# A change to a kernel

A Trainium2 kernel in raw Bass. Each change is traced through the code before it is run; then its result is given, and at the end why.

## The inputs

From the reference program:

~~~python
D_MODEL = 1024
BATCH = 1
SEQ = 512
DEPTH = 1
DEC_BATCH = 8
DEC_SEQ = 8
PAST_LEN = 4096
PAGE_SIZE = 128
POOL_WIDTH = D_MODEL
POOL_WINDOWS = (2, 4, 8, 16)
POOL_GROUPS = len(POOL_WINDOWS)
POOL_GROUP_DIM = POOL_WIDTH // POOL_GROUPS
POOL_BUF = max(POOL_WINDOWS) - 1
LRU_WIDTH = D_MODEL
LRU_HEADS = 8
LRU_HEAD_DIM = LRU_WIDTH // LRU_HEADS
CONV_WIDTH = 4
LRU_C = 8.0
N_BRANCH = 2
IN_WIDTH = POOL_WIDTH + 2 * LRU_WIDTH + N_BRANCH * D_MODEL
PEER_HEADS = 8
PEER_NKEYS = 128
PEER_EXPERTS = PEER_NKEYS * PEER_NKEYS
PEER_TOPK = 16
PEER_DKEY = 256
PEER_DHALF = PEER_DKEY // 2
PEER_BLOCK = 256
NORM_EPS = 1e-6
F32 = jnp.float32
kernel_name = "hybrid_pool_rglru_peer_adaln_step"
~~~

The reference program's inputs, by name, type and shape:

~~~text
x_prompt: float32 [1, 512, 1024]
x_sample: float32 [8, 8, 1024]
c_prompt: float32 [1, 1024]
c_sample: float32 [8, 1024]
state_pool: float32 [1, 8, 15, 1024]
state_conv: float32 [1, 8, 3, 1024]
state_lru: float32 [1, 8, 1024]
norm1: float32 [1, 1024]
norm2: float32 [1, 1024]
w_ada: float32 [1, 1024, 6144]
b_ada: float32 [1, 6144]
w_in: float32 [1, 1024, 5120]
b_gate: float32 [1, 2048]
pool_mix: float32 [1, 4, 256, 256]
pool_scale: float32 [1, 1024]
conv_w: float32 [1, 4, 1024]
conv_b: float32 [1, 1024]
w_rg: float32 [1, 8, 128, 128]
b_rg: float32 [1, 1024]
w_ig: float32 [1, 8, 128, 128]
b_ig: float32 [1, 1024]
lru_lambda: float32 [1, 1024]
w_branch_a: float32 [1, 1024, 1024]
w_branch_b: float32 [1, 1024, 1024]
w_out: float32 [1, 1024, 1024]
w_q: float32 [1, 1024, 2048]
sub_keys: float32 [1, 8, 2, 128, 128]
expert_u: float32 [1, 16384, 1024]
expert_v: float32 [1, 16384, 1024]
final_norm: float32 [1024]
~~~

## The kernel

This version passes the check below. Parts that the changes do not touch are left out, as marked.

~~~python
from contextlib import ExitStack
import concourse.bass as bass
from concourse import mybir
P = 128
D = 1024
KT = D // P
SEQ, SB, ST = 512, 8, 8
NS = SB * ST
NR = SB + 1
WINDOWS = (2, 4, 8, 16)
PB = max(WINDOWS) - 1
CW = 4
CB = CW - 1
HEADS, NKEYS, TOPK = 8, 128, 16
SLOTS = HEADS * TOPK
EPS = 1e-6
LOWEST = -3.0e38
GROUP_P = (128, 384)
GROUP_S = (NS, 0)
N_MAX = max(GROUP_P)
TILES = 5
# ... lines 22 to 28 stand in the diff
ALU, ACT, AX = mybir.AluOpType, mybir.ActivationFunctionType, mybir.AxisListType
PER = {"ada": 24, "modT": 1, "ss1": 1, "xb": 8, "rgig": 16, "yb": 8, "u": 8, "mix": 8, "mg": 16, "bb": 8,
       "ba": 8, "out": 8, "ss2": 1, "q": 16, "tok": 4, "score": 4, "g2": 2}
COLS = {"xb": 4, "u": 0, "yb": 8, "mg": 12, "bb": 0, "ba": 0, "out": 0, "q": 0}
def dense_units(g):
    units = [("norm", g, 0)]
    units += [("xb", g, b) for b in range(4)] + [("yb", g, 0), ("rgig", g, 0), ("yb", g, 1), ("yb", g, 2), ("yb", g, 3)]
    units += [("lru", g, 0)] + [("u", g, b) for b in range(4)]
    units += [("mg", g, b) for b in range(2)] + [("mix", g, 0)] + [("mg", g, b) for b in range(2, 8)]
    units += [(k, g, b) for k in ("ba", "bb", "out") for b in range(4)]
    units += [("norm", g, 1)] + [("q", g, b) for b in range(8)]
# ... lines 40 to 57 stand in the diff
    if kind == "ada":
        return [("ada", 0, i) for i in range(24)] + [("modT", 0, 0)]
    if kind == "norm":
        return [(("ss1", "ss2")[b], g, 0)]
    if kind in COLS:
        return [(kind, g, 2 * b), (kind, g, 2 * b + 1)]
    if kind in ("rgig", "mix"):
# ... lines 65 to 72 stand in the diff
PRODUCTS = [p for unit in SCHEDULE for p in products_of(unit)]
NUMBER = {p: n for n, p in enumerate(PRODUCTS)}
def nth(product):
    kind, g, i = product
    return g * PER[kind] + i + 1
def weight_blocks():
    blocks = []
    for unit in SCHEDULE:
        kind, g, b = unit
        if kind == "ada":
# ... lines 83 to 90 stand in the diff
def trunk(nc, A):
    ctx = ExitStack()
    with ctx:
        def sb(name, shape, dt=F32):
            return ctx.enter_context(nc.sbuf_tensor("t_" + name, shape, dt))
        def sem(name):
            return ctx.enter_context(nc.semaphore(name))
        CEXT = KT * (N_MAX + CB)
        UEXT = KT * (N_MAX + PB)
        NB = KT * N_MAX
# ... lines 101 to 108 left out
        def cols(name, g):
            n = GROUP_S[g] + GROUP_P[g]
            return region(name, KT * n).rearrange("p (k n) -> p k n", k=KT)
# ... lines 112 to 115 left out
        v_rows = sb("v_rows", [P, NV, D])
# ... lines 117 to 120 left out
        ident = sb("ident", [P, P])
        ident2 = sb("ident2", [P, NS])
        select = sb("select", [NR, 2, P])
        inv_count = sb("inv_count", [P, len(WINDOWS), 16])
        iota16 = sb("iota16", [P, 16])
# ... lines 126 to 136 left out
        pool_tail = sb("pool_tail", [P, KT, PB])
# ... lines 138 to 140 left out
        idx0 = sb("idx0", [P, 2, SLOTS], U32)
        gsm0 = sb("gsm0", [P, 2, SLOTS])
        step_idx = sb("step_idx", [P, 2, TOPK], U32)
# ... lines 144 to 150 stand in the diff
        state = tok0[:, 0:2, :].rearrange("p a d -> p (a d)")
        state_pool = state[:, 0:KT * SB * PB].rearrange("p (k b t) -> p k b t", k=KT, b=SB)
        s1 = KT * SB * PB
# ... lines 154 to 159 left out
        choice = region("pool", 12 * SLOTS).rearrange("p (a s) -> p a s", s=SLOTS)
        top_i = choice[:, 0:2, :].bitcast(U32).rearrange("p a (h k) -> p (a h) k", k=TOPK)
        best_j = choice[:, 2, :].bitcast(U32).rearrange("p (h k) -> p h k", k=TOPK)
        part_u = choice[:, 3:5, :].bitcast(U32)
        exps = choice[:, 5, :]
        def idx_of(t):
            return idx0[:, t, :] if t < 2 else choice[:, 4 + t, :].bitcast(U32)
        def gsm_of(t):
            return gsm0[:, t, :] if t < 2 else choice[:, 7 + t, :]
# ... lines 169 to 174 left out
        const_in, c_in, bias_in, norm_in, x_in, state_in = (sem(x) for x in (
            "const_in", "c_in", "bias_in", "norm_in", "x_in", "state_in"))
        weight_in = [sem(f"weight_in{i}") for i in range(NW)]
        ready = {k: sem(f"{k}_ready") for k in PER}
# ... lines 179 to 192 stand in the diff
        def sizes(g):
            return GROUP_S[g], GROUP_P[g], GROUP_S[g] + GROUP_P[g]
        def conv_ext(g):
            s, p, n = sizes(g)
            w = (s // ST) * (ST + CB) + p + CB
            rows = region("conv", KT * w).rearrange("p (k w) -> p k w", k=KT)
            smp = rows[:, :, 0:w - p - CB].rearrange("p k (b t) -> p k b t", t=ST + CB) if s else None
            return smp, rows[:, :, w - p - CB:w]
        def pool_ext(g):
            s, p, n = sizes(g)
            w = (s // ST) * (ST + PB) + p + PB
            rows = region("pool", KT * w).rearrange("p (k w) -> p k w", k=KT)
            smp = rows[:, :, 0:w - p - PB].rearrange("p k (b t) -> p k b t", t=ST + PB) if s else None
            return rows, smp, rows[:, :, w - p - PB:w]
        def queries(g):
            n = sizes(g)[2] + GROUP_S[g]
# ... lines 209 to 214 stand in the diff
            sp.dma_start(c_t[:, :, :], A["c_t"]).then_inc(c_in, 16)
            sp.dma_start(b_ada, A["b_ada"].broadcast_to([NR, 6 * D])).then_inc(bias_in, 16)
            def load_weights(n):
                unit, _ = BLOCKS[n]
                kind, g, b = unit
                if n >= NW:
                    last = BLOCKS[n - NW][1]
                    sp.wait_ge(ready[last[0]], nth(last))
                slot = weights[:, n % NW, :]
                if kind == "rgig":
                    dst = slot.rearrange("p (a h n) -> p a h n", a=2, h=HEADS)
# ... lines 226 to 233 stand in the diff
                else:
                    name = {"ada": "w_ada", "bb": "w_branch_b", "ba": "w_branch_a", "out": "w_out", "q": "w_q"}.get(kind, "w_in")
                    c = (COLS.get(kind, 0) + b) * WB
                    src = A[name][:, :, c:c + WB]
                    dst = slot.rearrange("p (k n) -> p k n", k=KT)
                sp.dma_start(dst, src).then_inc(weight_in[n % NW], 16)
            for n in range(len(BLOCKS)):
                load_weights(n)
                if n == 2:
                    sp.dma_start(cols("x", 0), A["x_t0"]).then_inc(x_in, 16)
# ... lines 244 to 258 left out
        def _(pool):
# ... lines 260 to 262 left out
            def fetch_step(t, i, par, number):
                nc.gpsimd.tensor_copy(step_idx[:, par, :], idx_of(t)[:, bass.ds(i * TOPK, TOPK)]).then_inc(idx_copied, 1)
                pool.wait_ge(idx_copied, number + 1)
                for rows, slots, free, landed, table in ((u_rows, NU, u_free, u_in, A["expert_u"]),
                                                         (v_rows, NV, v_free, v_in, A["expert_v"])):
                    for k in range(TOPK):
                        pool.wait_ge(free, 1)
                        pool.sem_inc(free, -1)
                        pool.indirect_dma_start(
                            out=rows[:, k % slots, :], out_offset=None, in_=table,
# ... lines 273 to 287 stand in the diff
            def begin(product):
                n = NUMBER[product]
                assert n == done[0]
                done[0] += 1
                if n >= NBANK:
                    old = PRODUCTS[n - NBANK]
                    pe.wait_ge(taken[old[0]], nth(old))
                return banks[n % NBANK]
            def block_of(unit):
                n = BLOCK_NO[unit]
                seen = sum(16 * (1 + (u[0] == "rgig")) for m, (u, _) in enumerate(BLOCKS[:n + 1]) if m % NW == n % NW)
                pe.wait_ge(weight_in[n % NW], seen)
                return weights[:, n % NW, :]
# ... lines 301 to 370 left out
            def token_rows(t):
                g = int(t >= 2)
                for i in range(4):
# ... lines 374 to 380 left out
                    for j in range(4):
                        k = 4 * (i % 2) + j
                        if t:
                            lo = first_col(t, NS)
                            tile = src[:, k, lo:lo + P]
                        else:
# ... lines 387 to 403 stand in the diff
            def open_sum(t, first):
                m = rows_of(t)
                if first:
                    pe.wait_ge(norm_in, 16)
                    if t:
                        pe.wait_ge(v_read, t)
                for j in range(2):
# ... lines 411 to 423 stand in the diff
                elif kind == "norm":
                    norm(g, b)
                elif kind in COLS:
                    columns(kind, g, b)
                elif kind == "rgig":
                    lru_gates(g)
                elif kind == "mix":
# ... lines 431 to 446 stand in the diff
                        bank = begin(("g2", g, i))
                        pe.wait_ge(taken["ada"], 24)
                        finish(nc.tensor.matmul(bank[:, 0:512], select[:, int(g > 0), :], g2_rows[:, i * 512:(i + 1) * 512], start=True, stop=True), ("g2", g, i))
        @block.scalar
        def _(act):
            for dst, name in ((vecs, "vecs"), (ident, "ident"), (ident2, "ident2"), (select, "select"), (inv_count, "inv_count"), (iota16, "iota16")):
                act.dma_start(dst[:], A[name]).then_inc(const_in, 16)
# ... lines 454 to 458 left out
            def linked(ins):
                ins.then_inc(act_self, 1)
                selfs[0] += 1
                act.wait_ge(act_self, selfs[0])
            def take(product):
                act.wait_ge(ready[product[0]], nth(product))
                return banks[NUMBER[product] % NBANK]
            def norm(g, which):
                s, p, n = sizes(g)
                x, h, sq = cols("x", g), cols("h", g), cols("pool", g)
# ... lines 469 to 475 stand in the diff
                act.wait_ge(ms_done, 2 * g + which + 1)
                nc.scalar.activation(rstd[:, 0:n], ms[:, 0:n], ACT.Sqrt).then_inc(std_done, 1)
                act.wait_ge(coef_done, 1)
# ... lines 479 to 482 left out
            def columns(kind, g, b):
                s, p, n = sizes(g)
                for c in (2 * b, 2 * b + 1):
# ... lines 486 to 489 left out
                    if kind == "xb":
                        smp, prm = conv_ext(g)
                        if c == 0 and g:
                            act.wait_ge(taken["bb"], nth(("bb", g - 1, 7)))
                        if s:
                            nc.scalar.activation(smp[:, c, :, CB:], bank[:, 0:NS].rearrange("p (b t) -> p b t", b=SB), ACT.Copy)
# ... lines 496 to 503 stand in the diff
                    elif kind == "yb":
                        nc.scalar.activation(cols("gy", g)[:, c, :], bank[:, 0:n], ACT.Gelu_apprx_tanh).then_inc(taken[kind], 1)
                    elif kind == "mg":
                        if c == 0:
                            act.wait_ge(scan_done, g + 1)
                        if c == 8:
                            act.wait_ge(pooled_done, 4 * (g + 1))
                        dst = cols(("conv", "gb")[c // 8], g)[:, c % 8, :]
                        nc.scalar.activation(dst, bank[:, 0:n], ACT.Sigmoid, bias=vec(("b_gate_a", "b_gate_b")[c // 8])[:, c % 8:c % 8 + 1]).then_inc(taken[kind], 1)
                    elif kind == "q":
# ... lines 514 to 517 left out
                        nc.scalar.activation(q[:, c, at:], bank[:, 0:n], ACT.Copy).then_inc(taken[kind], 1)
            def lru_gates(g):
                n = sizes(g)[2]
                for c in range(KT):
                    for a, (dst, bias) in enumerate((("conv", "b_rg"), ("i", "b_ig"))):
                        bank = take(("rgig", g, 2 * c + a))
                        nc.scalar.activation(cols(dst, g)[:, c, :], bank[:, 0:n], ACT.Sigmoid, bias=vec(bias)[:, c:c + 1]).then_inc(taken["rgig"], 1)
            def lru(g):
                r = cols("conv", g)
# ... lines 527 to 534 stand in the diff
                for c in range(KT):
                    bank = take(("mix", g, c))
                    if c == 0 and g == 0:
                        pass
                    nc.scalar.activation(z[:, c, :], bank[:, 0:n], ACT.Copy, scale=vec("pool_scale")[:, c:c + 1]).then_inc(taken["mix"], 1)
            def token_rows(t):
                for i in range(4):
                    bank = take(("tok", t, i))
                    if i == 0 and t == 0:
                        act.wait_ge(scan_done, 1)
                        act.wait_ge(pooled_done, 4)
                        act.wait_ge(out_done, 16 * 3)
                    if i == 0 and t == 2:
                        act.wait_ge(taken["ba"], nth(("ba", 1, 7)))
# ... lines 549 to 567 stand in the diff
                act.wait_ge(v_tile, t + 1)
                nc.scalar.activation(y, v_sum[0:m, :], ACT.Copy).then_inc(v_read, 1)
# ... lines 570 to 572 left out
                nc.scalar.activation(fin[0:m, 2:3], fin[0:m, 1:2], ACT.Sqrt).then_inc(ystd, 1)
            for kind, g, b in SCHEDULE:
# ... lines 575 to 579 left out
                elif kind in COLS:
# ... lines 581 to 584 left out
                    if kind == "mg" and (g, b) == (0, 7):
                        act.wait_ge(tails, 4)
                        act.dma_start(A["lru_s"], lru_s[:, :, :]).then_inc(out_done, 16)
                        act.dma_start(A["pool_s"], pool_s).then_inc(out_done, 16)
                elif kind == "rgig":
                    lru_gates(g)
                elif kind == "lru":
                    lru(g)
                elif kind == "mix":
# ... lines 594 to 606 stand in the diff
                        act.wait_ge(yready, 1)
                        act.dma_start(A["y_sample"], h2_rows(0)[0:NS, :]).then_inc(out_done, 16)
        @block.vector
        def _(dve):
            V = nc.vector
            steps = [0]
            counts = {}
            def link(ins):
                steps[0] += 1
                ins.then_inc(dve_step, 1)
                dve.wait_ge(dve_step, steps[0])
            def mark(ins, s, n):
                ins.then_inc(s, 1)
                dve.wait_ge(s, n)
# ... lines 621 to 648 left out
                    V.tensor_tensor(dst, bank[0:NR, 0:WB], b_ada[:, i * WB:(i + 1) * WB], ALU.add).then_inc(taken["ada"], 1)
# ... lines 650 to 659 left out
            def norm(g, which):
# ... lines 661 to 680 left out
                else:
                    dve.sem_inc(h_sample, 1)
# ... lines 683 to 693 stand in the diff
                xc = cols("xc", g)
                if g and b == 0:
                    link(V.tensor_copy(prm[:, :, 0:CB], conv_tail[:, :, :]))
                for c in (2 * b, 2 * b + 1):
                    dve.wait_ge(taken["xb"], nth(("xb", g, c)))
# ... lines 699 to 704 left out
                    for t in range(1, CW):
                        dve.wait_ge(dve_step, steps[0])
                        for out, tap in parts:
                            V.scalar_tensor_tensor(out=out, in0=tap(t), scalar=vec(f"conv_w{t}")[:, c:c + 1], in1=out, op0=ALU.mult, op1=ALU.add).then_inc(dve_step, 1)
                            steps[0] += 1
                    dve.wait_ge(dve_step, steps[0])
                    if s:
                        link(V.tensor_copy(conv_s[:, c, :, :], smp[:, c, :, ST:]))
                    V.tensor_copy(conv_tail[:, c, :], prm[:, c, p:]).then_inc(conv_done, 1)
                if b == 3:
                    dve.wait_ge(conv_done, KT * (g + 1))
# ... lines 716 to 730 stand in the diff
                    link(V.tensor_copy(bx[:, :, s], bx_first[:, :]))
                    a0, b0 = by_seq(a)[:, :, :, 0], by_seq(bx)[:, :, :, 0]
# ... lines 733 to 743 left out
                link(V.tensor_copy(lru_tail[:, :], xc[:, :, n - 1]))
                dve.sem_inc(tails, 1)
# ... lines 746 to 757 stand in the diff
                w = rows.shape[2]
                pooled = cols("i", g)
                two = slice(2 * q, 2 * q + 2)
                dve.wait_ge(taken["u"], nth(("u", g, 2 * q + 1)))
                half = 2 * w
                sums = [region("gb", NB)[:, i * half:(i + 1) * half].rearrange("p (k w) -> p k w", k=2) for i in range(2)]
                src, lag = rows[:, two, :], 1
                for level in range(q + 1):
                    dst = sums[level % 2]
                    lo = 2 * lag - 1
# ... lines 768 to 810 left out
            cand = scratch_h[:, 0:2048]
            less = scratch_gb[:, 0:2048]
            less4 = scratch_h[:, 2048:2560].rearrange("p (i n) -> p i n", i=4)
            top_v = scratch_h[:, 2560:2816].rearrange("p (h k) -> p h k", h=16)
            top_f = scratch_h[:, 2816:3072].rearrange("p (h k) -> p h k", h=16)
            best_v = scratch_gb[:, 2048:2176].rearrange("p (h k) -> p h k", h=8)
            part_f = [scratch_gb[:, 2176 + 128 * i:2304 + 128 * i] for i in range(2)]
            chosen = [scratch_gb[:, 2432 + 128 * i:2560 + 128 * i] for i in range(2)]
            sums8 = scratch_gb[:, 2688:2696]
            def batch(instructions):
                for ins in instructions:
# ... lines 822 to 833 stand in the diff
                    batch(V.max(top_v[:, h, 0:8], s[j]) for j, h in enumerate(hp))
                    batch(V.max_index(top_i[:, h, 0:8], top_v[:, h, 0:8], s[j]) for j, h in enumerate(hp))
                    batch(V.match_replace(less4[:, j, :], top_v[:, h, 0:8], s[j], LOWEST) for j, h in enumerate(hp))
# ... lines 837 to 885 stand in the diff
                    dve.wait_ge(u_in[k % NU], number * (16 * TOPK // NU) + 16 * (k // NU + 1))
                    ins = V.tensor_tensor_reduce(out=row, in0=row, in1=h2, scale=1.0, scalar=0.0, op0=ALU.mult, op1=ALU.add,
                                                 accum_out=dots[:, k:k + 1])
# ... lines 889 to 896 stand in the diff
                dve.wait_ge(v_read, t + 1)
                for i in range(2):
                    bank = take(("g2", t, i))
                    half = slice(i * 512, (i + 1) * 512)
# ... lines 901 to 910 left out
            for kind, g, b in SCHEDULE:
# ... lines 912 to 918 left out
                    lru(g)
                elif kind == "u":
# ... lines 921 to 933 stand in the diff
           "pool_s": (P, KT, SB, PB), "conv_s": (P, KT, SB, CB), "lru_s": (P, KT, SB)}
def kernel(x_prompt, x_sample, c_prompt, c_sample, state_pool, state_conv, state_lru, norm1, norm2, w_ada, b_ada,
# ... lines 936 to 943 left out
    def rows(a):
# ... lines 945 to 973 left out
    A, launched = {}, {}
# ... lines 975 to 977 left out
        A[name] = nc.dram_tensor("in_" + name, a.shape, mybir.dt.from_np(a.dtype), kind="ExternalInput").ap()
    for name, shape in OUTPUTS.items():
        A[name] = nc.dram_tensor("out_" + name, shape, F32, kind="ExternalOutput").ap()
    for name in ("w_ada", "w_in", "w_branch_a", "w_branch_b", "w_out", "w_q"):
        A[name] = A[name].rearrange("(k p) n -> p k n", p=P)
# ... lines 983 to 992 left out
~~~

## The check

Each version is built for the chip and then run in the instruction-level simulator with its race detector on. The run must end, and the outputs must be finite and agree with the reference within bounds. A version can fail by a data race, a semaphore race, a deadlock, NaN or inf, wrong values, a read of memory that it has not written, or a refusal by the build. The simulator fills memory that was never written with NaN and refuses most reads of bytes that still belong to an earlier tile.

## Change 1, to the kernel above

~~~diff
--- before.py
+++ after.py
@@ -22,7 +22,10 @@
 TILE_STEPS = (4, 8, 8, 8, 8)
 STEP0 = (0, 4, 12, 20, 28)
 WB = 256
-NW, NU, NV, ND, NBANK = 3, 4, 8, 4, 6
+NW, NU, NV, NBANK = 3, 4, 8, 6
+PAIRS = TOPK // 2
+PEELED = 3
+CHOICE_PLACES, DENSE_PLACES = 7, 32
 VEC = ("norm1", "norm2", "pool_scale", "conv_b", "b_rg", "b_ig", "lru_lambda",
        "conv_w0", "conv_w1", "conv_w2", "conv_w3", "b_gate_a", "b_gate_b")
 F32, U32 = mybir.dt.float32, mybir.dt.uint32
@@ -40,18 +43,37 @@
     return units
 def group_tiles(g):
     return (0, 1) if g == 0 else (2, 3, 4)
+def choice_units(t, z):
+    return [("keytop", t, z), ("pairtop", t, z), ("number", t, z)]
+def spread(units, places, first, last):
+    for n, unit in enumerate(units):
+        places[first + n * (last - first) // len(units)].append(unit)
 def schedule():
-    s = [("ada", 0, 0)] + dense_units(0)
-    s += [("tok", t, 0) for t in group_tiles(0)] + [("topk", t, 0) for t in group_tiles(0)]
-    rest = dense_units(1) + [("tok", t, 0) for t in group_tiles(1)]
+    s = [("ada", 0, 0)] + dense_units(0) + [("tok", t, 0) for t in group_tiles(0)] + choice_units(0, 0)
     steps = [(t, i) for t in group_tiles(0) for i in range(TILE_STEPS[t])]
+    places = [[] for _ in range(3 * len(steps))]
+    spread(choice_units(0, 1) + choice_units(1, 0) + choice_units(1, 1), places, 0, CHOICE_PLACES)
+    spread(dense_units(1), places, CHOICE_PLACES, DENSE_PLACES)
+    spread([("tok", 2, 0)] + choice_units(2, 0), places, DENSE_PLACES, len(places))
+    places[-1] += choice_units(2, 1)
+    closing = []
     for n, (t, i) in enumerate(steps):
-        s += [("step", t, i)]
-        s += [("final", t, 0)] if i == TILE_STEPS[t] - 1 else []
-        s += rest[n * len(rest) // len(steps):(n + 1) * len(rest) // len(steps)]
+        s += [("dots", t, i)] + closing + places[3 * n] + [("sums", t, (i, 0))] + places[3 * n + 1] + [("sums", t, (i, 1))]
+        s += places[3 * n + 2]
+        closing = [("final", t, 0)] if i == TILE_STEPS[t] - 1 else []
     for t in group_tiles(1):
-        s += [("topk", t, 0), ("steps", t, 0), ("final", t, 0)]
-    return s
+        after = t + 1 if t + 1 < TILES else None
+        peeled = PEELED if after else 1
+        places = [[] for _ in range(3 * peeled)]
+        if after:
+            spread([("tok", after, 0)] + choice_units(after, 0) + choice_units(after, 1), places, 0, len(places))
+        for i in range(peeled):
+            s += [("dots", t, i)] + closing + places[3 * i] + [("sums", t, (i, 0))] + places[3 * i + 1] + [("sums", t, (i, 1))]
+            s += places[3 * i + 2]
+            closing = []
+        s += [("loop", t, peeled)]
+        closing = [("final", t, 0)]
+    return s + closing
 SCHEDULE = schedule()
 def products_of(unit):
     kind, g, b = unit
@@ -65,8 +87,8 @@
         return [(kind, g, i) for i in range(PER[kind])]
     if kind in ("tok",):
         return [(kind, g, i) for i in range(4)]
-    if kind == "topk":
-        return [("score", g, i) for i in range(4)]
+    if kind == "keytop":
+        return [("score", g, i) for i in (2 * b, 2 * b + 1)]
     if kind == "final":
         return [("g2", g, i) for i in range(2)]
     return []
@@ -83,8 +105,8 @@
             blocks += [(("ada", 0, i), ("ada", 0, i)) for i in range(24)]
         elif kind in COLS or kind in ("rgig", "mix"):
             blocks.append((unit, products_of(unit)[-1]))
-        elif kind == "topk" and g in (0, 2):
-            blocks.append((("keys", int(g > 0), 0), ("score", group_tiles(int(g > 0))[-1], 3)))
+        elif kind == "keytop":
+            blocks.append((unit, products_of(unit)[-1]))
     return blocks
 BLOCKS = weight_blocks()
 BLOCK_NO = {unit: n for n, (unit, _) in enumerate(BLOCKS)}
@@ -144,7 +166,6 @@
         dots = sb("dots", [P, TOPK])
         gelus = sb("gelus", [P, TOPK])
         wts = sb("wts", [P, TOPK])
-        diag = sb("diag", [P, ND, P])
         fin = sb("fin", [P, 4])
         banks = [ctx.enter_context(nc.psum_tensor(f"bank{i}", [P, 512], F32)) for i in range(NBANK)]
         v_sum = ctx.enter_context(nc.psum_tensor("v_sum", [P, D], F32))
@@ -179,14 +200,14 @@
         taken = {k: sem(f"{k}_taken") for k in PER}
         silu_done, zeros_done, square_done, std_done, h_scaled, h_prompt, h_sample = (sem(x) for x in (
             "silu_done", "zeros_done", "square_done", "std_done", "h_scaled", "h_prompt", "h_sample"))
-        ms_done, ext_filled, conv_done, tanh_done, sqrt_done, scan_done, gy_done, pooled_done, exp_done, centered = (
-            sem(x) for x in ("ms_done", "ext_filled", "conv_done", "tanh_done", "sqrt_done", "scan_done", "gy_done",
+        ms_done, one_plus, conv_done, tanh_done, sqrt_done, scan_done, gy_done, pooled_done, exp_done, centered = (
+            sem(x) for x in ("ms_done", "one_plus", "conv_done", "tanh_done", "sqrt_done", "scan_done", "gy_done",
                              "pooled_done", "exp_done", "centered"))
         dve_step, coef_done, idx_done = sem("dve_step"), sem("coef_done"), sem("idx_done")
         u_in = [sem(f"u_in{i}") for i in range(NU)]
         v_in = [sem(f"v_in{i}") for i in range(NV)]
-        u_free, v_free, idx_copied, dots_done, gelu_done, wts_done, diag_done, v_begun = (sem(x) for x in (
-            "u_free", "v_free", "idx_copied", "dots_done", "gelu_done", "wts_done", "diag_done", "v_begun"))
+        u_free, v_free, idx_copied, dots_done, gelu_done, wts_done, scaled_done, paired_done = (sem(x) for x in (
+            "u_free", "v_free", "idx_copied", "dots_done", "gelu_done", "wts_done", "scaled_done", "paired_done"))
         v_tile, v_read, act_self, yfin, ysq, ymean, ystd, yready, tails, out_done = (sem(x) for x in (
             "v_tile", "v_read", "act_self", "yfin", "ysq", "ymean", "ystd", "yready", "tails", "out_done"))
         N_CONST, N_NORM = 6, 1
@@ -209,6 +230,8 @@
             return arena[:, place["xc"]:place["xc"] + 2 * KT * n].rearrange("p (k n) -> p k n", k=2 * KT)
         def by_seq(view):
             return view[:, :, 0:NS].rearrange("p k (b t) -> p k b t", b=SB)
+        def half_pairs(half):
+            return range(half * PAIRS // 2, (half + 1) * PAIRS // 2)
         block = ctx.enter_context(nc.Block())
         @block.sync
         def _(sp):
@@ -226,8 +249,9 @@
                     sp.dma_start(dst[:, 0], A["w_rg"]).then_inc(weight_in[n % NW], 16)
                     sp.dma_start(dst[:, 1], A["w_ig"]).then_inc(weight_in[n % NW], 16)
                     return
-                if kind == "keys":
-                    src, dst = A["keys_t"], slot
+                if kind == "keytop":
+                    half = HEADS * NKEYS
+                    src, dst = A["keys_t"][:, b * half:(b + 1) * half], slot[:, 0:half]
                 elif kind == "mix":
                     src = A["pool_mix"]
                     dst = slot.rearrange("p (g k n) -> p g k n", g=4, k=2)
@@ -273,15 +297,18 @@
                             in_offset=bass.IndirectOffsetOnAxis(ap=step_idx[:, par, k:k + 1], axis=0),
                         ).then_inc(landed[k % slots], 16)
             for kind, t, i in SCHEDULE:
-                if kind == "step":
-                    if i == 0:
-                        pool.wait_ge(idx_done, t + 1)
-                    fetch_step(t, i, i % 2, STEP0[t] + i)
-                if kind == "steps":
-                    pool.wait_ge(idx_done, t + 1)
-                    with pool.Fori(0, TILE_STEPS[t] // 2) as pair:
-                        for par in range(2):
-                            fetch_step(t, pair * 2 + par, par, pair * 2 + (STEP0[t] + par))
+                if kind == "dots":
+                    if i % (TILE_STEPS[t] // 2) == 0:
+                        pool.wait_ge(idx_done, 2 * t + 1 + 2 * i // TILE_STEPS[t])
+                    fetch_step(t, i, (STEP0[t] + i) % 2, STEP0[t] + i)
+                if kind == "loop":
+                    pool.wait_ge(idx_done, 2 * t + 2)
+                    with pool.Fori(0, (TILE_STEPS[t] - i) // 2) as pair:
+                        for j in range(2):
+                            fetch_step(t, pair * 2 + (i + j), (STEP0[t] + i + j) % 2, pair * 2 + (STEP0[t] + i + j))
+                    if (TILE_STEPS[t] - i) % 2:
+                        last = TILE_STEPS[t] - 1
+                        fetch_step(t, last, (STEP0[t] + last) % 2, STEP0[t] + last)
         @block.tensor
         def _(pe):
             done = [0]
@@ -387,17 +414,17 @@
                             tile = h_twice[:, k, :] if i < 2 else src[:, k, 0:NS]
                         ins = nc.tensor.transpose(bank[0:tile.shape[1], j * P:(j + 1) * P], tile, ident[:, :])
                     finish(ins, product)
-            def scores(t):
+            def scores(t, z):
                 g = int(t >= 2)
-                keys = block_of(("keys", g, 0)).rearrange("p (h n) -> p h n", h=2 * HEADS)
+                keys = block_of(("keytop", t, z)).rearrange("p (h n) -> p h n", h=2 * HEADS)
                 q = queries(g)
                 lo = first_col(t, P) if t else 0
                 pe.wait_ge(taken["q"], nth(("q", g, 15)))
-                for i in range(4):
+                for i in (2 * z, 2 * z + 1):
                     product = ("score", t, i)
                     bank = begin(product)
                     for j in range(4):
-                        ins = nc.tensor.matmul(bank[:, j * P:(j + 1) * P], q[:, 4 * i + j, lo:lo + P], keys[:, 4 * i + j, :], start=True, stop=True)
+                        ins = nc.tensor.matmul(bank[:, j * P:(j + 1) * P], q[:, 4 * i + j, lo:lo + P], keys[:, 4 * (i - 2 * z) + j, :], start=True, stop=True)
                     finish(ins, product)
             def rows_of(t):
                 return NS if t == 0 else P
@@ -411,13 +438,14 @@
                     ins = nc.tensor.matmul(v_sum[0:m, j * 512:(j + 1) * 512], zeros[:, 0:m], final_norm[0:1, 0:512], start=first, stop=not first)
                 if not first:
                     ins.then_inc(v_tile, 1)
-            def sum_step(t, number):
+            def sum_pairs(t, number, pairs):
                 m = rows_of(t)
-                for k in range(TOPK):
-                    pe.wait_ge(v_in[k % NV], number * (16 * TOPK // NV) + 16 * (k // NV + 1))
-                    pe.wait_ge(diag_done, number * TOPK + (k + 1))
-                    nc.tensor.matmul(v_sum[0:m, 0:512], diag[:, k % ND, 0:m], v_rows[:, k % NV, 0:512], start=False, stop=False).then_inc(v_begun, 1)
-                    nc.tensor.matmul(v_sum[0:m, 512:D], diag[:, k % ND, 0:m], v_rows[:, k % NV, 512:D], start=False, stop=False).then_inc(v_free, 1)
+                add = ident2[:, :] if t == 0 else ident[:, :]
+                for j in pairs:
+                    pe.wait_ge(paired_done, number * PAIRS + (j + 1))
+                    row = v_rows[:, (2 * j + 1) % NV, :]
+                    for half in (slice(0, 512), slice(512, D)):
+                        nc.tensor.matmul(v_sum[0:m, half], add, row[:, half], start=False, stop=False).then_inc(v_free, 1)
             for kind, g, b in SCHEDULE:
                 if kind == "ada":
                     ada()
@@ -431,16 +459,15 @@
                     mix(g)
                 elif kind == "tok":
                     token_rows(g)
-                elif kind == "topk":
-                    scores(g)
-                elif kind == "step":
-                    if b == 0:
+                elif kind == "keytop":
+                    scores(g, b)
+                elif kind == "sums":
+                    if b == (0, 0):
                         open_sum(g, True)
-                    sum_step(g, STEP0[g] + b)
-                elif kind == "steps":
-                    open_sum(g, True)
-                    with pe.Fori(0, TILE_STEPS[g]) as i:
-                        sum_step(g, i + STEP0[g])
+                    sum_pairs(g, STEP0[g] + b[0], half_pairs(b[1]))
+                elif kind == "loop":
+                    with pe.Fori(0, TILE_STEPS[g] - b) as i:
+                        sum_pairs(g, i + (STEP0[g] + b), range(PAIRS))
                 elif kind == "final":
                     open_sum(g, False)
                     for i in range(2):
@@ -469,7 +496,7 @@
                 if which == 0:
                     act.wait_ge(x_in, 16 * (g + 1))
                     if g:
-                        act.wait_ge(idx_done, 2)
+                        act.wait_ge(idx_done, 4)
                 else:
                     act.wait_ge(taken["out"], nth(("out", g, 7)))
                 nc.scalar.activation(sq, x, ACT.Square).then_inc(square_done, 1)
@@ -496,8 +523,6 @@
                         nc.scalar.activation(prm[:, c, CB:], bank[:, s:n], ACT.Copy).then_inc(taken[kind], 1)
                     elif kind == "u":
                         rows, smp, prm = pool_ext(g)
-                        if c == 0:
-                            act.wait_ge(scan_done, g + 1)
                         if s:
                             nc.scalar.activation(smp[:, c, :, PB:], bank[:, 0:NS].rearrange("p (b t) -> p b t", b=SB), ACT.Copy)
                         nc.scalar.activation(prm[:, c, PB:], bank[:, s:n], ACT.Copy).then_inc(taken[kind], 1)
@@ -527,8 +552,8 @@
                 act.wait_ge(taken["rgig"], nth(("rgig", g, 15)))
                 for c in range(KT):
                     nc.scalar.activation(r[:, c, :], r[:, c, :], ACT.Tanh, scale=sp4[:, c:c + 1]).then_inc(tanh_done, 1)
-                act.wait_ge(tanh_done, KT * (g + 1))
-                nc.scalar.activation(cols("pool", g), r, ACT.Sqrt).then_inc(sqrt_done, 1)
+                act.wait_ge(one_plus, g + 1)
+                nc.scalar.activation(r, r, ACT.Sqrt).then_inc(sqrt_done, 1)
             def mix(g):
                 n = sizes(g)[2]
                 z = cols("pool", g)
@@ -549,19 +574,20 @@
                     dst = (h2_rows, x1_rows)[i // 2](t)
                     m = NS if t == 0 and i >= 2 else P
                     nc.scalar.activation(dst[0:m, (i % 2) * 512:(i % 2 + 1) * 512], bank[0:m, :], ACT.Copy).then_inc(taken["tok"], 1)
-            def softmax_exp(t):
-                act.wait_ge(centered, t + 2)
-                nc.scalar.activation(exps, exps, ACT.Exp).then_inc(exp_done, 1)
-            def diagonals(t, number, first):
-                m = NS if t == 0 else P
+            def softmax_exp(t, z):
+                act.wait_ge(centered, 2 * t + z + 2)
+                half = exps[:, z * SLOTS // 2:(z + 1) * SLOTS // 2]
+                nc.scalar.activation(half, half, ACT.Exp).then_inc(exp_done, 1)
+            def gelu(number):
                 act.wait_ge(dots_done, number + 1)
                 nc.scalar.activation(gelus[:, :], dots[:, :], ACT.Gelu_apprx_tanh).then_inc(gelu_done, 1)
                 act.wait_ge(wts_done, number + 1)
-                for k in range(TOPK):
-                    if not (first and k < ND):
-                        act.wait_ge(v_begun, number * TOPK + (k + 2 - ND))
-                    src = ident2[:, :] if t == 0 else ident[:, :]
-                    nc.scalar.activation(diag[:, k % ND, 0:m], src, ACT.Copy, scale=wts[:, k:k + 1]).then_inc(diag_done, 1)
+            def scale_pairs(number, pairs):
+                for j in pairs:
+                    k = 2 * j + 1
+                    row = v_rows[:, k % NV, :]
+                    act.wait_ge(v_in[k % NV], number * (16 * TOPK // NV) + 16 * (k // NV + 1))
+                    nc.scalar.activation(row, row, ACT.Copy, scale=wts[:, k:k + 1]).then_inc(scaled_done, 1)
             def final(t):
                 m = NS if t == 0 else P
                 y = h2_rows(t)[0:m, :]
@@ -594,13 +620,16 @@
                     mix(g)
                 elif kind == "tok":
                     token_rows(g)
-                elif kind == "topk":
-                    softmax_exp(g)
-                elif kind == "step":
-                    diagonals(g, STEP0[g] + b, STEP0[g] + b == 0)
-                elif kind == "steps":
-                    with act.Fori(0, TILE_STEPS[g]) as i:
-                        diagonals(g, i + STEP0[g], False)
+                elif kind == "number":
+                    softmax_exp(g, b)
+                elif kind == "sums":
+                    if b[1] == 0:
+                        gelu(STEP0[g] + b[0])
+                    scale_pairs(STEP0[g] + b[0], half_pairs(b[1]))
+                elif kind == "loop":
+                    with act.Fori(0, TILE_STEPS[g] - b) as i:
+                        gelu(i + (STEP0[g] + b))
+                        scale_pairs(i + (STEP0[g] + b), range(PAIRS))
                 elif kind == "final":
                     final(g)
                     if g == 0:
@@ -683,11 +712,15 @@
                 if which == 0:
                     smp, prm = conv_ext(g)
                     rows, psmp, pprm = pool_ext(g)
-                    if g == 0:
+                    if g:
+                        link(V.tensor_copy(pprm[:, :, 0:PB], pool_tail[:, :, :]))
+                    else:
                         dve.wait_ge(state_in, 48)
                         dve.wait_ge(ready["modT"], 1)
                         link(V.tensor_copy(smp[:, :, :, 0:CB], state_conv))
                         link(V.memset(prm[:, :, 0:CB], 0.0))
+                        link(V.tensor_copy(psmp[:, :, :, 0:PB], state_pool))
+                        link(V.memset(pprm[:, :, 0:PB], 0.0))
             def conv(g, b):
                 s, p, n = sizes(g)
                 smp, prm = conv_ext(g)
@@ -716,15 +749,16 @@
                     dve.sem_inc(tails, 1)
             def lru(g):
                 s, p, n = sizes(g)
-                a, bx, xc, root, rc = cols("conv", g), cols("i", g), cols("xc", g), cols("pool", g), cols("gb", g)
+                a, bx, xc, rc = cols("conv", g), cols("i", g), cols("xc", g), cols("gb", g)
                 dve.wait_ge(taken["rgig"], nth(("rgig", g, 15)))
                 link(V.tensor_tensor(bx, bx, xc, ALU.mult))
                 if g == 0:
                     link(V.tensor_copy(bx_first[:, :], bx[:, :, s]))
+                dve.wait_ge(tanh_done, KT * (g + 1))
+                mark(V.tensor_scalar_add(rc, a, 1.0), one_plus, g + 1)
+                link(V.reciprocal(rc, rc))
                 dve.wait_ge(sqrt_done, g + 1)
-                link(V.tensor_scalar_add(rc, a, 1.0))
-                link(V.reciprocal(rc, rc))
-                link(V.scalar_tensor_tensor(out=bx, in0=bx, scalar=2.0, in1=root, op0=ALU.mult, op1=ALU.mult))
+                link(V.scalar_tensor_tensor(out=bx, in0=bx, scalar=2.0, in1=a, op0=ALU.mult, op1=ALU.mult))
                 link(V.tensor_tensor(bx, bx, rc, ALU.mult))
                 link(V.tensor_scalar(a, rc, 2.0, -1.0, ALU.mult, ALU.add))
                 if g == 0:
@@ -746,12 +780,6 @@
                 dve.sem_inc(scan_done, 1)
                 dve.wait_ge(taken["yb"], nth(("yb", g, 7)))
                 V.tensor_tensor(cols("gy", g), cols("gy", g), xc, ALU.mult).then_inc(gy_done, 1)
-                rows, smp, prm = pool_ext(g)
-                if g == 0:
-                    link(V.tensor_copy(smp[:, :, :, 0:PB], state_pool))
-                    link(V.memset(prm[:, :, 0:PB], 0.0))
-                else:
-                    link(V.tensor_copy(prm[:, :, 0:PB], pool_tail[:, :, :]))
             def pooling(g, q):
                 s, p, n = sizes(g)
                 rows, smp, prm = pool_ext(g)
@@ -822,12 +850,10 @@
                     ins.then_inc(dve_step, 1)
                     steps[0] += 1
                 dve.wait_ge(dve_step, steps[0])
-            def topk(t):
-                if t == 0:
-                    dve.wait_ge(ready["tok"], nth(("tok", 1, 3)))
-                if t == 2:
-                    dve.wait_ge(ready["tok"], nth(("tok", 4, 3)))
-                for i in range(4):
+            def key_tops(t, z):
+                if z == 0 and t in (0, 2):
+                    dve.wait_ge(ready["tok"], nth(("tok", 1 if t == 0 else 2, 3)))
+                for i in (2 * z, 2 * z + 1):
                     bank = take(("score", t, i))
                     s = [bank[:, j * P:(j + 1) * P] for j in range(4)]
                     hp = range(4 * i, 4 * i + 4)
@@ -837,49 +863,61 @@
                     dve.sem_inc(taken["score"], 1)
                     batch(V.max(top_v[:, h, 8:16], less4[:, j, :]) for j, h in enumerate(hp))
                     batch(V.max_index(top_i[:, h, 8:16], top_v[:, h, 8:16], less4[:, j, :]) for j, h in enumerate(hp))
-                halves = top_v.rearrange("p (h a) k -> p h a k", a=2)
-                first = halves[:, :, 0, :].rearrange("p h (k o) -> p h k o", o=1).broadcast_to([P, 8, 16, 16])
-                second = halves[:, :, 1, :].rearrange("p h (o k) -> p h o k", o=1).broadcast_to([P, 8, 16, 16])
-                grid = cand.rearrange("p (h k m) -> p h k m", h=8, k=16)
-                grid2 = less.rearrange("p (h k m) -> p h k m", h=8, k=16)
-                link(V.tensor_tensor(grid, first, second, ALU.add))
-                c = [cand[:, 256 * h:256 * h + 256] for h in range(8)]
-                l = [less[:, 256 * h:256 * h + 256] for h in range(8)]
-                batch(V.max(best_v[:, h, 0:8], c[h]) for h in range(8))
-                batch(V.max_index(best_j[:, h, 0:8], best_v[:, h, 0:8], c[h]) for h in range(8))
-                batch(V.match_replace(l[h], best_v[:, h, 0:8], c[h], LOWEST) for h in range(8))
-                batch(V.max(best_v[:, h, 8:16], l[h]) for h in range(8))
-                batch(V.max_index(best_j[:, h, 8:16], best_v[:, h, 8:16], l[h]) for h in range(8))
-                top = best_v[:, :, 0:1].broadcast_to([P, 8, 16])
-                e3 = exps.rearrange("p (h k) -> p h k", h=8)
+            H4 = HEADS // 2
+            def grid_of(x):
+                return x[:, 0:H4 * TOPK * TOPK].rearrange("p (h k m) -> p h k m", h=H4, k=TOPK)
+            def down(x):
+                return x.rearrange("p h (k o) -> p h k o", o=1).broadcast_to([P, H4, TOPK, TOPK])
+            def across(x):
+                return x.rearrange("p h (o k) -> p h o k", o=1).broadcast_to([P, H4, TOPK, TOPK])
+            def pair_tops(t, z):
+                halves = top_v.rearrange("p (h a) k -> p h a k", a=2)[:, z * H4:(z + 1) * H4]
+                link(V.tensor_tensor(grid_of(cand), down(halves[:, :, 0, :]), across(halves[:, :, 1, :]), ALU.add))
+                c = [cand[:, 256 * h:256 * h + 256] for h in range(H4)]
+                l = [less[:, 256 * h:256 * h + 256] for h in range(H4)]
+                v = [best_v[:, z * H4 + h, :] for h in range(H4)]
+                j = [best_j[:, z * H4 + h, :] for h in range(H4)]
+                batch(V.max(v[h][:, 0:8], c[h]) for h in range(H4))
+                batch(V.max_index(j[h][:, 0:8], v[h][:, 0:8], c[h]) for h in range(H4))
+                batch(V.match_replace(l[h], v[h][:, 0:8], c[h], LOWEST) for h in range(H4))
+                batch(V.max(v[h][:, 8:16], l[h]) for h in range(H4))
+                batch(V.max_index(j[h][:, 8:16], v[h][:, 8:16], l[h]) for h in range(H4))
+            def numbers(t, z):
+                mine = slice(z * H4 * TOPK, (z + 1) * H4 * TOPK)
+                heads = slice(z * H4, (z + 1) * H4)
+                top = best_v[:, heads, 0:1].broadcast_to([P, H4, TOPK])
+                e3 = exps[:, mine].rearrange("p (h k) -> p h k", h=H4)
+                V.tensor_tensor(e3, best_v[:, heads, :], top, ALU.subtract).then_inc(centered, 1)
+                bj = choice[:, 2, mine].bitcast(U32)
+                tops = top_f.rearrange("p (h a) k -> p h a k", a=2)[:, heads]
+                batch([V.tensor_scalar(part_u[:, 0, mine], bj, 4, None, ALU.logical_shift_right),
+                       V.tensor_scalar(part_u[:, 1, mine], bj, 15, None, ALU.bitwise_and),
+                       V.tensor_copy(top_f[:, 2 * z * H4:2 * (z + 1) * H4, :], top_i[:, 2 * z * H4:2 * (z + 1) * H4, :])])
+                batch([V.tensor_copy(part_f[a][:, mine], part_u[:, a, mine]) for a in range(2)])
+                count = iota16[:, :].rearrange("p (h k m) -> p h k m", h=1, k=1).broadcast_to([P, H4, TOPK, TOPK])
+                for a in range(2):
+                    want = down(part_f[a][:, mine].rearrange("p (h k) -> p h k", h=H4))
+                    link(V.tensor_tensor(grid_of(cand), count, want, ALU.is_equal))
+                    link(V.tensor_tensor(grid_of(less), grid_of(cand), across(tops[:, :, a, :]), ALU.mult))
+                    link(V.reduce_sum(chosen[a][:, mine].rearrange("p (h k) -> p h k", h=H4), grid_of(less), axis=AX.X))
+                first, second = (chosen[a][:, mine] for a in range(2))
+                link(V.scalar_tensor_tensor(out=first, in0=first, scalar=float(NKEYS), in1=second, op0=ALU.mult, op1=ALU.add))
+                dve.wait_ge(exp_done, 2 * t + z + 2)
+                link(V.reduce_sum(sums8[:, heads], e3, axis=AX.X))
+                link(V.reciprocal(sums8[:, heads], sums8[:, heads]))
+                inv = sums8[:, heads].rearrange("p (h o) -> p h o", o=1).broadcast_to([P, H4, TOPK])
                 if t:
-                    dve.wait_ge(idx_done, t)
-                V.tensor_tensor(e3, best_v, top, ALU.subtract).then_inc(centered, 1)
-                bj = choice[:, 2, :].bitcast(U32)
-                batch([V.tensor_scalar(part_u[:, 0, :], bj, 4, None, ALU.logical_shift_right),
-                       V.tensor_scalar(part_u[:, 1, :], bj, 15, None, ALU.bitwise_and),
-                       V.tensor_copy(top_f, top_i[:, :, :])])
-                batch([V.tensor_copy(part_f[a], part_u[:, a, :]) for a in range(2)])
-                tops = top_f.rearrange("p (h a) k -> p h a k", a=2)
-                for a in range(2):
-                    want = part_f[a].rearrange("p (h k o) -> p h k o", h=8, o=1).broadcast_to([P, 8, 16, 16])
-                    numbers = iota16[:, :].rearrange("p (h k m) -> p h k m", h=1, k=1).broadcast_to([P, 8, 16, 16])
-                    values = tops[:, :, a, :].rearrange("p h (o k) -> p h o k", o=1).broadcast_to([P, 8, 16, 16])
-                    link(V.tensor_tensor(grid, numbers, want, ALU.is_equal))
-                    link(V.tensor_tensor(grid2, grid, values, ALU.mult))
-                    link(V.reduce_sum(chosen[a].rearrange("p (h k) -> p h k", h=8), grid2, axis=AX.X))
-                link(V.scalar_tensor_tensor(out=chosen[0], in0=chosen[0], scalar=float(NKEYS), in1=chosen[1], op0=ALU.mult, op1=ALU.add))
-                link(V.tensor_copy(idx_of(t), chosen[0]))
-                dve.wait_ge(exp_done, t + 2)
-                link(V.reduce_sum(sums8, e3, axis=AX.X))
-                link(V.reciprocal(sums8, sums8))
-                inv = sums8.rearrange("p (h o) -> p h o", o=1).broadcast_to([P, 8, 16])
-                link(V.tensor_tensor(gsm_of(t).rearrange("p (h k) -> p h k", h=8), e3, inv, ALU.mult))
-                if t == 0:
-                    batch([V.tensor_copy(idx0[NS:P, 0, 0:64], idx0[NS:P, 0, 64:128]),
-                           V.tensor_copy(gsm0[NS:P, 0, 0:64], gsm0[NS:P, 0, 64:128])])
+                    batch([V.tensor_copy(idx_of(t)[:, mine], first),
+                           V.tensor_tensor(gsm_of(t)[:, mine].rearrange("p (h k) -> p h k", h=H4), e3, inv, ALU.mult)])
+                else:
+                    link(V.tensor_tensor(e3, e3, inv, ALU.mult))
+                    steps2 = slice(z * 2 * TOPK, (z + 1) * 2 * TOPK)
+                    for odd, rows in ((0, slice(0, NS)), (1, slice(NS, P))):
+                        batch([V.tensor_copy(dst[rows, 0, steps2].rearrange("p (h k) -> p h k", h=2),
+                                             src.rearrange("p (h a k) -> p h a k", a=2, k=TOPK)[rows, :, odd, :])
+                               for dst, src in ((idx0, first), (gsm0, exps[:, mine]))])
                 dve.sem_inc(idx_done, 1)
-            def dot_step(t, i, number):
+            def dots_of(t, number):
                 h2 = h2_rows(t)
                 for k in range(TOPK):
                     row = u_rows[:, k % NU, :]
@@ -889,8 +927,16 @@
                     ins.then_inc(u_free if k < TOPK - 1 else dots_done, 1)
                 dve.wait_ge(dots_done, number + 1)
                 dve.sem_inc(u_free, 1)
+            def weigh(t, i, number):
                 dve.wait_ge(gelu_done, number + 1)
-                V.tensor_tensor(wts[:, :], gelus[:, :], gsm_of(t)[:, bass.ds(i * TOPK, TOPK)], ALU.mult).then_inc(wts_done, 1)
+                mark(V.tensor_tensor(wts[:, :], gelus[:, :], gsm_of(t)[:, bass.ds(i * TOPK, TOPK)], ALU.mult), wts_done, number + 1)
+            def add_pairs(number, pairs):
+                for j in pairs:
+                    k = 2 * j
+                    one, two = v_rows[:, k % NV, :], v_rows[:, (k + 1) % NV, :]
+                    dve.wait_ge(v_in[k % NV], number * (16 * TOPK // NV) + 16 * (k // NV + 1))
+                    dve.wait_ge(scaled_done, number * PAIRS + (j + 1))
+                    V.scalar_tensor_tensor(out=two, in0=one, scalar=wts[:, k:k + 1], in1=two, op0=ALU.mult, op1=ALU.add).then_inc(paired_done, 1)
             def final(t):
                 m = NS if t == 0 else P
                 y, x1 = h2_rows(t)[0:m, :], x1_rows(t)[0:m, :]
@@ -921,13 +967,23 @@
                     pooling(g, b)
                 elif kind in ("ba", "bb", "out"):
                     gated(kind, g, b)
-                elif kind == "topk":
-                    topk(g)
-                elif kind == "step":
-                    dot_step(g, b, STEP0[g] + b)
-                elif kind == "steps":
-                    with dve.Fori(0, TILE_STEPS[g]) as i:
-                        dot_step(g, i, i + STEP0[g])
+                elif kind == "keytop":
+                    key_tops(g, b)
+                elif kind == "pairtop":
+                    pair_tops(g, b)
+                elif kind == "number":
+                    numbers(g, b)
+                elif kind == "dots":
+                    dots_of(g, STEP0[g] + b)
+                elif kind == "sums":
+                    if b[1] == 0:
+                        weigh(g, b[0], STEP0[g] + b[0])
+                    add_pairs(STEP0[g] + b[0], half_pairs(b[1]))
+                elif kind == "loop":
+                    with dve.Fori(0, TILE_STEPS[g] - b) as i:
+                        dots_of(g, i + (STEP0[g] + b))
+                        weigh(g, i + b, i + (STEP0[g] + b))
+                        add_pairs(i + (STEP0[g] + b), range(PAIRS))
                 elif kind == "final":
                     final(g)
 OUTPUTS = {"y_prompt": (SEQ, D), "y_sample": (NS, D), "pool_p": (P, KT, PB), "conv_p": (P, KT, CB), "lru_p": (P, KT),
~~~

### Trace

1. The hunks in order.
   - Constants: ND and `diag` go; PAIRS=8, PEELED=3 and place counts 7 and 32 appear.
   - Schedule: `topk` becomes `keytop`/`pairtop`/`number` per half z; `step` becomes `dots` plus two `sums`; `final` is delayed; tok 3 and tok 4 move into the tile 2 and tile 3 steps.
   - Products and weight blocks: score products and key blocks per half.
   - Semaphores: `ext_filled`, `diag_done`, `v_begun` out; `one_plus`, `scaled_done`, `paired_done` in.
   - SP and Pool: half key loads; new `idx_done` thresholds and parities.
   - PE: `scores(t, z)`, `sum_pairs`.
   - ACT: norm waits `idx_done` 4; `u` loses its `scan_done` wait; Sqrt runs in place; half softmax; `scale_pairs`.
   - DVE: pool extension filled in norm; lru reordered; split top-k with a changed `ready["tok"]` wait; `weigh`, `add_pairs`.

2. Value slots. Does the early `v_free` release a row still in use? For pair j, the odd row is scaled by ACT after its `v_in`, DVE waits `v_in` of the even row and `scaled_done` >= 8*number+j+1, then writes the odd row and increments `paired_done`. PE waits for that. The first matmul's increment frees the even row, whose last reader, DVE, has finished. The second frees the odd row, after both halves. The Trainium skill (TensorE page) states that matmuls complete in program order. Each step gives 16 increments for 16 fetches. With number=0, j=0: rows 0 and 1; j=7: rows 6 and 7 in the second use, wait 32. Number 35, j=0 expects 35*32+16. Counts agree.

3. `wts`, `gelus`, `dots`. Can `weigh(n+1)` overwrite `wts` while ACT scales with it? DVE's `add_pairs(n)` has waited `scaled_done` up to 8(n+1), so all scales of n are done. `mark` waits `wts_done` before DVE's own read. `gelus` is rewritten only after ACT waited `wts_done`. `dots` is rewritten only after `weigh(n)` waited `gelu_done` n+1. These close.

4. Pool thresholds. Tile 0: i=0 waits 1, i=2 waits 2. Tile 1: i=0 waits 3, i=4 waits 4. The nine choice units land at places 0,0,1,2,3,3,4,5,6, so number(1,1) is in step 2, before step 4 starts. Tile 2 loop: 8-3=5 steps, two register pairs plus one. Tile 4: 7 steps, three pairs plus one. STEP0 is even everywhere, so the parity alternates across tiles. No cycle: v rows 8 to 15 of step n need only `sums(n, 0)`, which DVE runs before `dots(n+1)`.

5. Tile 0 layout. Half z writes idx0 columns 32z to 32z+31: rows 0 to 63 take the even heads of the half, rows 64 to 127 the odd heads. `ident2` adds both row halves. Every head is covered once, and step i=2 starts at column 32, which half 1 wrote. Shapes are [64, 2, 16] on both sides.

6. lru. `one_plus` is marked after DVE read `a`; ACT then overwrites `a` with its Sqrt, and DVE reads it after `sqrt_done`. The reciprocal uses `rc` only. The pool region no longer holds the root, so the early `u` copies do not collide with it. The extension edges are written in DVE's norm, before pooling reads them. Group 1's Square into pool waits `idx_done` 4, which covers both tiles' choice state.

7. Scratch of the choice units. The old code said, for t == 2, `dve.wait_ge(ready["tok"], nth(("tok", 4, 3)))`. The new code waits only for ("tok", 2, 3). What did the old wait protect? It waits on PE having finished transposes, so it protects what PE reads. DVE uses `cand = scratch_h[:, 0:2048]` up to `scratch_h[:, 2816:3072]`, which is 3072 words, exactly NB = 8*384, the size of cols("h", 1). The line defining `scratch_h` is left out, and so is the one setting `src`; the name, the size, the `h_twice` use for i < 2, and the removed wait all place it over h. Norm 2 leaves its result in cols("h", g), from which the token rows come.

8. Order of units. Tok 3 now comes in tile 2's first peeled step: [dots 2,0], final 1, then places[0], where `spread` of 7 units over 9 places puts tok 3 at 0. The choice of tile 2, both halves, is scheduled before it on DVE. So `pair_tops(2, 0)` writes cand[:, 0:1024] while h of tiles 3 and 4 is still needed. Tile 3 of group 1 has lo=128, and its k=0 transpose reads words 128 to 255, inside cand. The content is overwritten.

9. Is the access also unordered? Products around it: score(2,2), score(2,3), g2(1,0), g2(1,1), tok(3,0). With NBANK 6, tok(3,0) waits for `taken` of the product six earlier, score(2,0), and tok(3,1) for score(2,1). PE's last `paired_done` wait belongs to sums(1,(7,1)), which DVE finished before keytop(2,1). Final 1 on PE closes v_sum and waits on `taken` of tok(2,2), tok(2,3) and ada. keytop(2,1)'s key-block wait is on a weight DMA. Nothing in this chain reaches DVE's `pair_tops(2, 1)`, which rewrites cand[:, 0:1024]. PE's tok(3,0) read of words 128 to 255 and DVE's write of them have no semaphore between them. The same holds for tile 3's `top_f` words 2816 to 2943 against the k=7 read in tok(3,1), as `numbers(2, 1)` writes them.

10. Later tiles repeat it: tok 4 is in tile 3's first step, after tile 3's choice units used the same scratch.

11. Weighing. The value-row pipeline, index counts and lru order close. The remaining fault is the shortened `ready["tok"]` wait: h of tiles 3 and 4 shares bytes with scratch. Data would be wrong in any case, but the unordered pair in step 9 would be met during the run, before any comparison with the reference. The forecast is a data race, with wrong values as the second choice; some doubt remains over the unprinted definition of `scratch_h`.

Verdict before the run: it fails with a data race (chance of passing: 17 in 100).

### Result

The version failed with a data race.

~~~text
RaceCondition: Single-core race (core 0)
READ(t_arena) without proper synchronization with prior op WRITE(t_arena) which is DVE instruction #1239, but this READ is only synchronized with DVE instructions through #1232.
Prior Instruction I-10917 : DVE TensorTensor wait:S[dve_step]>=631 out=[dt.float32@t_arena_set+3072:[[24720, 128], [1, 1024]]] in=[dt.float32@t_iota16_set:[[16, 128], [0, 4], [0, 16], [1, 16]], dt.float32@t_arena_set+23824:[[24720, 128], [1, 64], [0, 16]]] op=AluOpType.is_equal  update:S[dve_step]++1
Current Instruction I-7408 :  PE Matmult wait:S[h_sample]>=4 out=[dt.float32@bank1_set:[[512, 128], [1, 128]]] in=[dt.float32@t_ident_set:[[128, 128], [1, 128]], dt.float32@t_arena_set+3200:[[24720, 128], [1, 128]]] start_tensor_calc=True stop_tensor_calc=True is_transpose=True tile_size=(128, 128) tile_position=(0, 0) 
~~~

## Trying a fix

Steps 7 to 9 found it. PE I-7408 reads word 3200, h plus 128, for `("tok", 3, 0)`. DVE I-10917 (#1239) is the `is_equal` into `cand` from `numbers(2, 0)`, a neighbour of step 9's write; the read is synchronized only through #1232.

~~~diff
--- before.py
+++ after.py
@@ -55,5 +55,5 @@
     spread(choice_units(0, 1) + choice_units(1, 0) + choice_units(1, 1), places, 0, CHOICE_PLACES)
     spread(dense_units(1), places, CHOICE_PLACES, DENSE_PLACES)
-    spread([("tok", 2, 0)] + choice_units(2, 0), places, DENSE_PLACES, len(places))
+    spread([("tok", t, 0) for t in group_tiles(1)] + choice_units(2, 0), places, DENSE_PLACES, len(places))
     places[-1] += choice_units(2, 1)
     closing = []
@@ -67,5 +67,5 @@
         places = [[] for _ in range(3 * peeled)]
         if after:
-            spread([("tok", after, 0)] + choice_units(after, 0) + choice_units(after, 1), places, 0, len(places))
+            spread(choice_units(after, 0) + choice_units(after, 1), places, 0, len(places))
         for i in range(peeled):
             s += [("dots", t, i)] + closing + places[3 * i] + [("sums", t, (i, 0))] + places[3 * i + 1] + [("sums", t, (i, 1))]
@@ -853,5 +853,5 @@
             def key_tops(t, z):
                 if z == 0 and t in (0, 2):
-                    dve.wait_ge(ready["tok"], nth(("tok", 1 if t == 0 else 2, 3)))
+                    dve.wait_ge(ready["tok"], nth(("tok", 1 if t == 0 else 4, 3)))
                 for i in (2 * z, 2 * z + 1):
                     bank = take(("score", t, i))
~~~

All group 1 transposes now precede tile 2's choice, and DVE waits for the last before touching scratch. Six units over four places fall at 32, 32, 33, 34, 34, 35, so tile 4's tokens precede that wait on PE and ACT, with no cycle. Banks and weight blocks follow the schedule. The token rows coexisted before the change. The main risk is a second fault in the register loops, which the stopped run may not have reached. Chance of passing: 83 in 100.

The patched version passed the check.

The run confirms that the race on h is gone and that the register loops pass too (not run on a chip). The patch cures the fault: tiles 3 and 4 leave h before DVE reuses it. It gives up placing their token transposes in the steps of tiles 2 and 3, the rest of the split choice stays. The lengthened wait was not tested apart from the new order of units.

## Why change 1 failed

A reader must finish with its bytes before they are reused as scratch; the rule follows from the code. In the passing kernel every group 1 tok unit came before the choice of tile 2, and DVE waited for ("tok", 4, 3).

A chip would be harmed too. `pair_tops(2, 0)` overwrites h words 0 to 1023 before the transposes of tiles 3 and 4, even where that write is ordered, so a semaphore alone could not save the data.

The trace in hindsight. Steps 7 to 9 decided it, and the forecast reached the true cause. Step 9 is false where it has `top_f` "words 2816 to 2943" written "as `numbers(2, 1)` writes them". Half z=1 covers rows 8 to 15 of `top_f`, words 2944 to 3071; words 2816 to 2943 belong to `numbers(2, 0)`. Step 9 also chose `pair_tops(2, 1)`, where the run met the earlier `numbers(2, 0)`. Step 7 rested on the left-out definition of `scratch_h`; the offsets in the message settle that `cand` lies over h. The repeat in step 10 was never reached in the failing run; the patched version removes it, since all group 1 tok units come before the choice of tile 2.

To carry over. When a schedule change moves readers past a unit that reuses their region as scratch, or when a wait on those readers is shortened, list every tile still to be read from that region and check that the scratch write is ordered after the last read of the bytes it overwrites.
